# A change to a kernel

A Trainium2 kernel in raw Bass. Each change is traced through the code before it is run; then its result is given, and at the end why.

## The inputs

From the reference program:

~~~python
D_MODEL = 1024
BATCH = 1
SEQ = 256
DEPTH = 1
HEAD_DIM = 128
H_DELTA = D_MODEL // HEAD_DIM
DK_DELTA = HEAD_DIM
DV_DELTA = HEAD_DIM
CONV_WIDTH = 4
CHUNK = 64
H_DIFF = D_MODEL // HEAD_DIM
DH_DIFF = HEAD_DIM // 2
DV_DIFF = HEAD_DIM
Q_BLOCK = 128
N_BUCKETS = 32
MAX_DISTANCE = 128
N_EXPERTS = 32
TOP_K = 4
D_FF = D_MODEL
SWIGLU_LIMIT = 7.0
SWIGLU_ALPHA = 1.702
EXPERT_BLOCK = 256
EPS = 1e-6
W_DELTA_QK = H_DELTA * DK_DELTA
W_DELTA_V = H_DELTA * DV_DELTA
W_DIFF_QK = H_DIFF * 2 * DH_DIFF
W_DIFF_V = H_DIFF * DV_DIFF
CONV_CH = 2 * W_DELTA_QK + W_DELTA_V
IN_SPLITS = (W_DELTA_QK, W_DELTA_QK, W_DELTA_V, W_DELTA_V, H_DELTA, H_DELTA,
             W_DIFF_QK, W_DIFF_QK, W_DIFF_V, D_MODEL, D_MODEL)
D_IN = sum(IN_SPLITS)
kernel_name = 'hybrid_gdn_diffattn_moe_block'
_drawn_inputs = setup_inputs
def setup_inputs(seed: int = 0) -> dict:
    key = jax.random.key(seed)
    ks = jax.random.split(key, 24)
    def nrm(k, shape, scale):
        return scale * jax.random.normal(k, shape, jnp.float32)
    dt = jnp.exp(jax.random.uniform(ks[5], (DEPTH, H_DELTA), jnp.float32, math.log(1e-3), math.log(1e-1)))
    return {
        'x': nrm(ks[0], (BATCH, SEQ, D_MODEL), 1.0),
        'g_mix': 1.0 + nrm(ks[1], (DEPTH, D_MODEL), 0.02),
        'w_in': nrm(ks[2], (DEPTH, D_MODEL, D_IN), D_MODEL ** -0.5),
        'b_gate': nrm(ks[3], (DEPTH, 2, D_MODEL), 0.1),
        'conv_w': nrm(ks[4], (DEPTH, CONV_WIDTH, CONV_CH), CONV_WIDTH ** -0.5),
        'a_log': jnp.log(jax.random.uniform(ks[6], (DEPTH, H_DELTA), jnp.float32, 1.0, 16.0)),
        'dt_bias': dt + jnp.log(-jnp.expm1(-dt)),
        'g_delta_out': 1.0 + nrm(ks[7], (DEPTH, DV_DELTA), 0.02),
        'q_norm': 1.0 + nrm(ks[8], (DEPTH, DH_DIFF), 0.02),
        'k_norm': 1.0 + nrm(ks[9], (DEPTH, DH_DIFF), 0.02),
        'lambda_q1': nrm(ks[10], (DEPTH, DH_DIFF), 0.1),
        'lambda_k1': nrm(ks[11], (DEPTH, DH_DIFF), 0.1),
        'lambda_q2': nrm(ks[12], (DEPTH, DH_DIFF), 0.1),
        'lambda_k2': nrm(ks[13], (DEPTH, DH_DIFF), 0.1),
        'g_subln': 1.0 + nrm(ks[14], (DEPTH, DV_DIFF), 0.02),
        'rel_bias': nrm(ks[15], (N_BUCKETS, H_DIFF), 0.5),
        'w_o': nrm(ks[16], (DEPTH, D_MODEL, D_MODEL), D_MODEL ** -0.5),
        'g_ffn': 1.0 + nrm(ks[17], (DEPTH, D_MODEL), 0.02),
        'w_router': nrm(ks[18], (DEPTH, D_MODEL, N_EXPERTS), D_MODEL ** -0.5),
        'b_router': nrm(ks[19], (DEPTH, N_EXPERTS), 0.01),
        'w_up': nrm(ks[20], (DEPTH, N_EXPERTS, D_MODEL, 2 * D_FF), D_MODEL ** -0.5),
        'b_up': nrm(ks[21], (DEPTH, N_EXPERTS, 2 * D_FF), 0.02),
        'w_down': nrm(ks[22], (DEPTH, N_EXPERTS, D_FF, D_MODEL), D_FF ** -0.5),
        'b_down': nrm(ks[23], (DEPTH, N_EXPERTS, D_MODEL), 0.02),
    }
def setup_inputs(seed=0):
    import zlib
    import numpy as np
    out = dict(_drawn_inputs(seed))
    spreads = {}
    factors = {'lambda_q1': 5.385, 'b_up': 5.65, 'b_down': 6.483, 'g_delta_out': 3.145}
    for name, (base, spread) in spreads.items():
        noise = np.random.default_rng([zlib.crc32(name.encode()), seed]).standard_normal(out[name].shape)
        drawn = base * np.exp(spread * noise) if base else spread * noise
        out[name] = __import__('jax').numpy.asarray(drawn.astype(out[name].dtype))
    for name, factor in factors.items():
        out[name] = (out[name] * factor).astype(out[name].dtype)
    return out
~~~

## The kernel

This version passes the check below. Parts that the changes do not touch are left out, as marked.

~~~python
import math
from contextlib import ExitStack
import concourse.bass as bass
import numpy as np
from concourse import mybir
F32 = mybir.dt.float32
BF16 = mybir.dt.bfloat16
I32 = mybir.dt.int32
U32 = mybir.dt.uint32
ALU = mybir.AluOpType
ACT = mybir.ActivationFunctionType
AX_X = mybir.AxisListType.X
# ... lines 13 to 28 left out
def block_kernel(nc, x, g_mix, w_in, b_gate, conv_w, a_log, dt_bias, g_delta_out, q_norm, k_norm,
                 lambda_q1, lambda_k1, lambda_q2, lambda_k2, g_subln, rel_bias, w_o, g_ffn,
                 w_router, b_router, w_up, b_up, w_down, b_down, out):
    _, T, D = x.shape
    NB = T // P
    KC = D // P
    H = D // P
# ... lines 36 to 86 left out
    after = {}
# ... lines 88 to 90 left out
    put(1, ("vt", 0))
    put(2, ("nr", 1), ("vt", 1))
# ... lines 93 to 101 left out
    put(17, ("yt", 0), ("ktd", 0))
# ... lines 103 to 107 left out
    put(23, ("yt", 1))
    put(24, ("o0",))
    put(25, ("qs",))
# ... lines 111 to 129 left out
        after[i].sort(key=lambda it: {"aw": 0, "a2": 0, "grow": 1, "a1": 3}.get(it[0], 2))
# ... lines 131 to 148 left out
    USES_A = {"kq", "kt", "vt", "n2", "y1", "y2", "y3", "yt", "s1", "o0", "ks", "qs", "o1"}
    nA = {it: i for i, it in enumerate([it for it in sched if it[0] in USES_A])}
# ... lines 151 to 153 left out
    with ctx:
# ... lines 155 to 157 left out
        def sem(name):
            return ctx.enter_context(nc.semaphore(name))
# ... lines 160 to 188 left out
        Vp = heads_of(ring[:, 1, 0:2 * D])
# ... lines 190 to 193 left out
        kend = ring[:, 7, 2 * D:3 * D].rearrange("p (h j) -> p h j", h=H)
        S1 = ring[:, 7, 3 * D:].rearrange("p (h j) -> p h j", h=H)
        Y2 = [S1, kend]
# ... lines 197 to 238 left out
        OA_h = heads_of(buf_b[:, :])
# ... lines 240 to 245 left out
        psA = pb[:, 2:4, :].rearrange("p b (h j) -> p (b h) j", h=4)
# ... lines 247 to 251 left out
        m_dram = nc.dram_tensor("m_blocks", [64, 1024], F32)
        t_dram = nc.dram_tensor("t_blocks", [64, 1024], F32)
        at = [0]
        def small(n=16):
            at[0] += n
            return sm[:, at[0] - n:at[0]]
        def small_bh():
            return small(16).rearrange("p (b h) -> p b h", b=2)
        ba_a, beta, t1, t2, gg, gc, egc, bhat, kinv, qeps, so, rsd, odss, oss = (small_bh() for _ in range(14))
        kx, kw, ow, ox = (small_bh() for _ in range(4))
        kdec, negc, dtb, alog = (small(8) for _ in range(4))
        qs_, ks_, rq, rk, tq, tk = (small(32) for _ in range(6))
        ss, rr, rt2, lamc, lamv = small(2), small(2), small(2), small(2), small(4)
        mx, nmx, es, ers = (small(8).rearrange("p (i c) -> p i c", i=2) for _ in range(4))
        maxc, nrnd = small(1), small(1)
        gffn_pairs = small(8)
        ssx = small(4).rearrange("p (i b) -> p i b", i=2)
        ssp = small(4).rearrange("p (b n) -> p b n", b=2)
        conv_c = par[:, 0:96].rearrange("p (w t) -> p w t", w=4)
        gmix_c, gffn_c, qkn_c = par[:, 96:104], par[:, 104:112], small(1)
        kn_c = small(1)
        moe, moe2 = buf_a, buf_b
        xg = moe[:, 0:512].rearrange("p (c s) -> p c s", c=8)
        glu, lin = moe[:, 512:1024], moe[:, 1024:1536]
        sgm = moe[:, 1536:2048]
        act = lin
        xgt = sgm
        actT = moe2[:, 0:512].rearrange("p (j h s) -> p j h s", j=4, h=2)
        ys = moe2[:, 0:512]
        GT = moe2[:, 512:768]
        selg = moe2[:, 768:1024].rearrange("p (b s) -> p b s", b=2)
        sel = plan[:, 0:128].rearrange("p (b s) -> p b s", b=2)
        posm = plan[:, 128:448].rearrange("p (b c) -> p b c", b=2)
        gate4 = plan[:, 448:768].rearrange("p (b c) -> p b c", b=2)
        oh4 = late[:, 0:256].rearrange("p (b j e) -> p b j e", b=2, j=4)
        lg = late[:, 256:320].rearrange("p (b e) -> p b e", b=2)
        gat = late[:, 320:384].rearrange("p (b e) -> p b e", b=2)
        top8 = late[:, 384:400].rearrange("p (b e) -> p b e", b=2)
        idx8 = late[:, 400:416].rearrange("p (b e) -> p b e", b=2)
        wtop = late[:, 432:440].rearrange("p (b e) -> p b e", b=2)
        s4, t4 = late[:, 440:442], late[:, 442:444]
        chob = late[:, 448:480].bitcast(BF16).rearrange("p (b e) -> p b e", b=2)
        x1T = hT
        idx_u = idx8.bitcast(U32)
        s_x = [sem(f"x_half_loaded_{i}") for i in range(2)]
        s_par, s_small, s_rbld, s_wba = sem("params_loaded"), sem("small_and_lambdas_loaded"), sem("rel_bias_loaded"), sem("wba_loaded")
        s_rows = sem("gain_rows_loaded")
        s_gmx = sem("g_mix_loaded")
        s_piece = [sem(f"w_loaded_{i}") for i in range(3)]
        s_q = {q: sem(f"w_quarter_loaded_{q}") for q in ("B11", "B22", "B21")}
        s_tb, s_t3b, s_t, s_t3 = sem("growing_sum_begun"), sem("third_sum_begun"), sem("first_sum_added"), sem("third_sum_added")
        s_pool, s_dve, s_act = sem("pool_chain"), sem("dve_chain"), sem("act_chain")
        s_const = sem("identity_then_constants_built")
        s_bupld, s_bup, s_bgst = sem("b_up_loaded"), sem("b_up_split"), sem("b_up_terms_placed")
        s_t5st, s_t5 = sem("t5_rows_stored"), sem("t5_bias_loaded")
        s_ss, s_tr, s_xT, s_hT = sem("row_squares"), sem("transposes_done"), sem("scaled_xT_blocks_ready"), sem("hT_halves_then_their_sums_ready")
        s_w0, s_w1 = [sem(f"first_tile_half_loaded_{i}") for i in range(2)], sem("second_tile_then_own_line_loaded")
        s_rr = sem("rr_ready_then_turned_then_copied")
        s_ptr, s_parc = sem("g_mix_then_params_transposed"), sem("params_ready")
        s_pj, s_pjf = sem("projections_done"), sem("projections_taken")
        s_cf, s_tadd = sem("group_results_ready"), sem("quarter_added_by_vector")
        s_conv, s_sig, s_silu = sem("conv_done"), sem("conv_tanh_done"), sem("silu_done")
        s_sq, s_nmm = sem("norm_squares_ready"), sem("norm_sums_done")
        s_bap, s_bact, s_bdve = sem("beta_a_projected"), sem("beta_a_act_steps"), sem("beta_a_dve_steps")
        s_ug, s_gcp, s_gc, s_grow = sem("g_ready"), sem("gc_summed"), sem("gc_ready"), sem("gc_rows_turned")
        s_kdd, s_kda, s_dif, s_dex = sem("kdec_difference_then_key_factors"), sem("kdec_ready"), sem("decay_difference"), sem("decay_ready")
        s_psA, s_psAf = sem("psA_steps_done"), sem("psA_steps_taken")
        s_psB, s_psBf = sem("psB_steps_done"), sem("psB_steps_taken")
        s_mst, s_m32, s_tc = sem("m_stored"), sem("m_blocks_loaded_then_inverse_stored"), sem("inverse_blocks_ready")
        s_t0 = [sem(f"inverse_loaded_{b}") for b in range(NB)]
        s_off, s_s0 = sem("t0_zeroed_then_inverse_begun_then_m_diagonal_cleared"), sem("s0_ready")
        s_var, s_root = sem("variance_ready"), sem("inverse_root_ready")
        s_bar = sem("beta_a_rows_summed_then_copied")
        s_nrow, s_nt = sem("norm_rows_copied"), sem("norm_rows_turned_then_taken")
        s_sqp, s_red = sem("qd_kd_squared"), sem("qd_kd_reduced")
        s_kds = sem("kd_scaled")
        s_lam = sem("lambda_ready")
        s_lg, s_nm, s_ex = sem("logits_done"), sem("row_max_ready"), sem("exp_done")
        s_aw, s_atr, s_aT = sem("attn_weights_ready"), sem("attn_transposed"), sem("attnT_ready")
        s_od, s_ode = sem("attn_output_done"), sem("attn_output_taken")
        s_oap, s_oar = sem("oa_squared"), sem("oa_reduced")
        s_gs, s_gm, s_gd = sem("gate_tanh_done"), sem("gate_product_done"), sem("oa_factor_then_scaled_then_gain_product_done")
        s_mix, s_mtr, s_mixT = sem("mix_ready"), sem("mix_transposed"), sem("mixT_ready")
        s_wo, s_x1 = sem("w_o_product_done"), sem("x1_ready")
        s_lr, s_top, s_tex, s_cho = sem("router_logits_done"), sem("top_values_ready"), sem("top_exp_done"), sem("choice_ready")
        s_cs, s_plan = sem("positions_summed"), sem("route_plan_ready")
        s_ml, s_bdn, s_wrt = sem("moe_params_loaded"), sem("b_down_loaded"), sem("router_scaled")
        s_xtr1, s_x1T, s_xTl, s_zero, s_gpad = sem("x1_transposed"), sem("x1T_ready"), sem("last_x1T_quarters_ready"), sem("moe_tiles_zeroed"), sem("padded_gates_ready")
        s_sst = sem("x1_half_squares")
        s_x1q, s_xtrq = sem("last_x1_quarters_ready"), sem("last_x1_quarters_transposed")
        s_slab = [sem(f"slab_loaded_{i}") for i in range(PERIOD)]
        s_sused = sem("slabs_used")
        s_upb = sem("last_up_second_columns_loaded")
        s_dna = sem("last_but_one_down_second_half_loaded")
        s_dnb = [sem(f"last_down_row_{j}_loaded") for j in (2, 3)]
        s_sel, s_sele, s_selg = sem("token_selection_ready"), sem("bias_selection_ready"), sem("gate_selection_ready")
        s_gath0 = sem("first_half_of_first_tokens_gathered")
        s_gath, s_xgt, s_xtr = sem("tokens_gathered"), sem("gathered_rows_taken"), sem("gathered_transposed")
        s_xg, s_up0, s_up, s_glu, s_lin = sem("token_halves_ready"), sem("up_first_half_done"), sem("up_done"), sem("glu_ready"), sem("lin_ready")
        s_sgm, s_actv, s_actr, s_actT = sem("swiglu_sigmoid_done"), sem("act_ready"), sem("act_transposed"), sem("actT_ready")
        s_dn, s_ys, s_gtr, s_GT, s_comb = sem("down_done"), sem("ys_ready"), sem("gates_then_their_selections_transposed"), sem("GT_ready"), sem("expert_combined")
        s_mdve = sem("moe_dve_chain")
        s_fin, s_res, s_resa, s_out = sem("all_experts_summed"), sem("result_ready"), sem("result_ready_act"), sem("result_stored")
        block = ctx.enter_context(nc.Block())
        win = w_in[0]
        def w_piece(n):
            c = GROUPS[n // 2] + 512 * (n % 2)
            return win[:, c:c + 512].rearrange("(k p) n -> p k n", p=P)
        def w_quarter(g, q):
            k, n = q if g == Z else (int(q in ("B21", "B22")), int(q in ("B11", "B21")))
            return win[4 * P * k:4 * P * k + 4 * P, GROUPS[3 + g] + 512 * n:GROUPS[3 + g] + 512 * n + 512].rearrange("(k p) n -> p k n", p=P)
        def quarter_at(g, q):
            return quarter(g, q).rearrange("p (k n) -> p k n", k=4)
        def w_o_at(n, k):
            i, half = W_O_PLACES[(n, k)]
            return ring[:, i, 2 * D * half:2 * D * half + 2 * D].rearrange("p (k n) -> p k n", k=4)
        def w_o_quarter(n, k):
            return w_o[0][4 * P * k:4 * P * k + 4 * P, 512 * n:512 * n + 512].rearrange("(k p) n -> p k n", p=P)
        Z_LOADED, W_O_LOADED = {0: (2, 64), 1: (0, 80)}, {0: (1, 80), 1: (2, 96)}
        def turn_of(g):
            return SEVEN.index(g) + 1
        def results(g, n):
            return 5 * (turn_of(g) - 1) + n
        def group_out(g, k):
            b, n_ = OUTS[k]
            if g >= GA:
                return gate_out[k]
            return (qdt, kdt, vd, gz)[g][:, b, 512 * n_:512 * n_ + 512]
        def piece_at(n):
            return ring[:, w_place(n), :].rearrange("p (k n) -> p k n", n=512)
        def piece_count(n):
# ... lines 383 to 387 left out
        def _(sp):
# ... lines 389 to 403 left out
            def load(s):
                m = s % PERIOD
                if s == PERIOD - 1:
                    sp.dma_start(slot(s)[:, 2 * D:4 * D], slab(s)[:, 2 * D:4 * D]).then_inc(s_dnb[0], 16)
                    sp.sem_inc(s_dnb[1], 16)
# ... lines 409 to 418 left out
                else:
                    sp.dma_start(slot(s), slab(s)).then_inc(s_slab[m], 16)
                    if m == LAST_UP % PERIOD:
                        sp.sem_inc(s_upb, 16)
                    elif m == NEXT_DOWN % PERIOD:
                        sp.sem_inc(s_dna, 16)
                    elif m == LAST_DOWN % PERIOD:
                        sp.sem_inc(s_dnb[0], 16)
                        sp.sem_inc(s_dnb[1], 16)
            def front_dead(i):
                if i <= 1:
                    sp.wait_ge(s_psAf, nA[("o1",)] + 1)
                elif i == 2:
                    sp.wait_ge(s_psAf, nA[("o1",)] + 1)
# ... lines 433 to 482 left out
            sp.wait_ge(s_psAf, nA[("kq", 1, 1)] + 1)
# ... lines 484 to 570 left out
            def refill(j, r, e):
# ... lines 572 to 584 left out
                if j == LAST_UP % PERIOD:
                    sp.sem_inc(s_upb, 16)
                elif j == NEXT_DOWN % PERIOD:
                    sp.sem_inc(s_dna, 16)
                elif j == LAST_DOWN % PERIOD:
                    sp.sem_inc(s_dnb[0], 16)
                    sp.sem_inc(s_dnb[1], 16)
# ... lines 592 to 616 left out
        def _(pool):
# ... lines 618 to 641 left out
            pool.sem_inc(s_const, 1)
# ... lines 643 to 661 left out
            pool.sem_inc(s_bup, 1)
# ... lines 663 to 665 left out
            pool.sem_inc(s_off, 1)
# ... lines 667 to 686 left out
                pool.dma_start(quarter_at(g, "T3"), w_quarter(g, "B22"), accum_op=ALU.add).then_inc(s_t3, 16)
            pool.wait_ge(s_mst, 16 * 8)
            for b in range(NB):
                for d in range(4):
                    ins = pool.memset(Mt[32 * d:32 * d + 32, b, :, 32 * d:32 * d + 32], 0.0)
            ins.then_inc(s_off, 1)
            pool.wait_ge(s_off, 3)
            first_sum(KD)
            third_sum(KD)
            first_sum(VD)
            third_sum(VD)
            first_sum(GA)
            pool.wait_ge(s_psA, nA[("y3", 1)] + 1)
            pool.dma_start(gbias, b_gate.to_broadcast([P, 2, D])).then_inc(s_ml, 16)
            third_sum(GA)
            first_sum(GB)
            third_sum(GB)
            pool.wait_ge(s_mtr, 4)
            link(pool.memset(ys, 0.0))
            pool.memset(selg, 0.0).then_inc(s_zero, 1)
            for n_ in range(2):
                pool.dma_start(ys[64 * n_:64 * n_ + E, :], b_down[0][:, 512 * n_:512 * n_ + 512]).then_inc(s_bdn, 16)
        @block.scalar
        def _(act_e):
            sc = nc.scalar
            n = [0]
            def link(ins):
                n[0] += 1
                ins.then_inc(s_act, 1)
                act_e.wait_ge(s_act, n[0])
            act_e.dma_start(rows2[0:8, :], g_mix[0:1].rearrange("a (t p) -> (a t) p", p=P)).then_inc(s_gmx, 16)
            act_e.dma_start(par_rows[0:96, :], conv_w[0].rearrange("w (t p) -> (w t) p", p=P)).then_inc(s_par, 16)
            act_e.dma_start(rows2[8:16, :], g_ffn[0:1].rearrange("a (t p) -> (a t) p", p=P)).then_inc(s_par, 16)
            for i, src in enumerate((q_norm, k_norm)):
                for m in range(2):
                    act_e.dma_start(rows2[16 + i:17 + i, 64 * m:64 * m + 64], src[0:1, :]).then_inc(s_par, 16)
            act_e.wait_ge(s_const, 1)
            sc.activation(maxc, ident[:, 0:1], ACT.Sqrt)
            for i in range(2):
                act_e.wait_ge(s_x[i], 16)
                for b in range(NB):
                    sc.activation(xsq[:, b, 512 * i:512 * i + 512], xt[:, b, 512 * i:512 * i + 512], ACT.Square, accum_out=ssx[:, i, b:b + 1]).then_inc(s_ss, 1)
            def root(name, y, w):
                act_e.wait_ge(s_var, ROOTS.index(name) + 1)
                sc.activation(y, w, ACT.Sqrt).then_inc(s_root, 1)
            root("x", rr, rt2)
            act_e.wait_ge(s_rr, 2)
            sc.copy(rr_rows, pb[:, 7, P:P + T]).then_inc(s_rr, 1)
            def tok2(ap):
                return ap.rearrange("p (b j) -> p b j", b=2)
            def silu_out(t):
                return vT[:, t - 16, :].rearrange("p (b j) -> p b j", b=2) if t >= 16 else kqT[:, t % 8, :, t // 8, :]
            def conv_tanh(t):
                act_e.wait_ge(s_conv, t + 1)
                if t >= 3:
                    act_e.wait_ge(s_silu, t - 2)
                sc.activation(sg[:, t % 3, :], acc[:, t % 3, :], ACT.Tanh).then_inc(s_sig, 1)
            def square(t):
                act_e.wait_ge(s_silu, t + 1)
                if t >= 4:
                    act_e.wait_ge(s_nmm, t - 3)
                sc.activation(tok2(sqb[:, t % 4, :]), silu_out(t), ACT.Square).then_inc(s_sq, 1)
# ... lines 749 to 759 stand in the diff
            def take_turned_weights(h):
                act_e.wait_ge(s_atr, h + 1)
                if h >= 2:
                    act_e.wait_ge(s_od, h - 1)
                sc.copy(aT[h % 2], pb[:, 6, 0:3 * P].rearrange("p (k q) -> p k q", k=3)).then_inc(s_aT, 1)
            COPIED = {"P5": 0, "P1": 2, "P6": 3}
            USED = {"P3": 0, "P2": 1, "P4": 2}
            LAST_USED = {"P6": 0, "P3": 1, "P2": 2, "P4": 3}
            def use(g, k):
                b, n_ = OUTS[k]
                cols = slice(512 * n_, 512 * n_ + 512)
                if g == VD:
                    return
                act_e.wait_ge(s_cf, results(g, k + 2))
                if g == KD and k == 0:
                    act_e.wait_ge(s_red, 1)
                if g == KD:
                    sc.activation(sq_c[:, b, cols], group_out(g, k), ACT.Square).then_inc(s_sqp, 1)
                else:
                    sc.activation(gate_out[k], gate_out[k], ACT.Tanh, scale=0.5).then_inc(s_gs, 1)
            for it in sched:
                if it[0] == "tile":
                    t = it[1]
                    if t >= NRAW:
                        act_e.wait_ge(s_pj, t + 1)
                        act_e.wait_ge(s_pjf, t)
                        if t >= 3:
                            act_e.wait_ge(s_conv, t - 2)
                        sc.copy(raw[:, t % 3, :], pb[:, t % 2, 0:T]).then_inc(s_pjf, 1)
                    if t >= 1:
                        conv_tanh(t - 1)
                    if 2 <= t < 18:
# ... lines 792 to 805 stand in the diff
                        ins = sc.copy(ba_rows[b], pb[64 * b:64 * b + 2 * H, 6, 0:P])
                    ins.then_inc(s_bar, 1)
                elif it[0] == "nc":
                    act_e.wait_ge(s_nmm, 8 * it[1] + 8)
                    for b in range(NB):
                        ins = sc.copy(norm_rows[it[1]][b], pb[64 * b:64 * b + H, 7 - it[1], 0:P])
                    ins.then_inc(s_nrow, 1)
                elif it[0] == "bt":
                    act_e.wait_ge(s_bap, 1)
                    act_e.wait_ge(s_small, 16 * 6)
                    sc.activation(alog, alog, ACT.Exp)
                    sc.activation(t1, pb[:, 6, 384:416].rearrange("p (b n) -> p b n", b=2)[:, :, 0:H], ACT.Exp, scale=-1.0).then_inc(s_bact, 1)
                    act_e.wait_ge(s_bdve, 1)
                    link(sc.activation(t2, t2, ACT.Exp, scale=-1.0))
                    sc.activation(t2, t2, ACT.Ln, bias=1.0).then_inc(s_bact, 1)
                    act_e.wait_ge(s_lam, 1)
                    sc.activation(lamv[:, 0:2], lamv[:, 0:2], ACT.Exp).then_inc(s_lam, 1)
                elif it[0] == "gc":
                    act_e.wait_ge(s_gc, 1)
                    sc.activation(egc, gc, ACT.Exp).then_inc(s_bact, 1)
                elif it[0] == "E":
                    act_e.wait_ge(s_kdd, 1)
                    sc.activation(kdec, kdec, ACT.Exp).then_inc(s_kda, 1)
                    for b in range(NB):
                        act_e.wait_ge(s_dif, b + 1)
                        sc.activation(EP[:, b], EP[:, b], ACT.Exp).then_inc(s_dex, 1)
                elif it == ("nr", 0):
                    root("k", kinv, kw)
                elif it[0] == "nq":
                    root("qd", rq, tq)
                elif it[0] == "nk":
                    root("kd", rk, tk)
                elif it[0] == "os":
                    act_e.wait_ge(s_psAf, nA[(("o0",), ("o1",))[it[1]]] + 1)
                    sc.activation(S0[:, it[1]], OA_h[:, it[1]], ACT.Square).then_inc(s_oap, 1)
                elif it[0] == "osum":
                    root("oa", so, ow)
                elif it[0] == "osc":
                    act_e.wait_ge(s_gd, 1)
                    for h in range(H):
                        ins = sc.activation(OA_h[:, it[1], h], OA_h[:, it[1], h], ACT.Copy, scale=so[:, it[1], h:h + 1])
                    ins.then_inc(s_gd, 1)
                elif it[0] == "odn":
                    root(f"od{it[1]}", rsd[:, :, it[1]:it[2]], ow[:, :, it[1]:it[2]])
                elif it[0] == "a2":
                    take_turned_weights(it[1])
                elif it[0] == "n2":
                    takeA(it, Mt[:, it[1]])
                elif it[0] == "y2":
                    takeA(it, Y2[it[1]])
                elif it[0] == "s1":
                    takeA(it, S1)
                elif it[0] == "o0":
                    act_e.wait_ge(s_psB, 4)
                    takeA(it, OA_h[:, 0])
                elif it[0] == "qt":
                    b = it[1]
                    act_e.wait_ge(s_psB, nB[it] + 1)
                    sc.copy(atq[:, :, b * P:(b + 1) * P], psB).then_inc(s_psBf, 1)
                elif it[0] == "u":
                    _, g, name = it
                    if g not in SEVEN:
                        b, n_, hf = name
# ... lines 869 to 875 left out
                        elif hf:
                            if i >= 2:
                                act_e.wait_ge(s_gm, i - 1)
                            sc.activation(tmpg[i % 2], src, ACT.Tanh, scale=0.5)
# ... lines 880 to 883 left out
                    if name in COPIED and g < GA:
                        act_e.wait_ge(s_pj, done[(g, name)])
                        if name == "P5" and g == VD:
                            act_e.wait_ge(s_psA, nA[("vt", 1)] + 1)
# ... lines 888 to 923 left out
            def root_of_squares(b):
                act_e.wait_ge(s_var, ROOTS.index(f"r{b}") + 1)
                act_e.wait_ge(s_sst, 2 * b + 2)
                sc.activation(rt2[:, b:b + 1], ssp[:, b, 1:2], ACT.Sqrt, bias=ss[:, b:b + 1], scale=1.0 / D).then_inc(s_root, 1)
# ... lines 928 to 951 left out
            with act_e.Fori(0, nr) as r:
                with act_e.Fori(0, E) as e:
                    k = r * E + e
                    take_rows(k + 1)
                    for n_ in range(2):
                        act_e.wait_ge(s_glu, 2 * k + n_ + 3)
                        sc.activation(sgm[:, 256 * n_:256 * n_ + 256], glu[:, 256 * n_:256 * n_ + 256], ACT.Sigmoid, scale=ALPHA).then_inc(s_sgm, 1)
# ... lines 959 to 973 left out
        def _(dve):
# ... lines 975 to 998 left out
            dve.sem_inc(s_rr, 1)
# ... lines 1000 to 1012 left out
            dve.sem_inc(s_parc, 1)
# ... lines 1014 to 1017 left out
                return ap.rearrange("p (b j) -> p b j", b=2)
            def conv(t):
                if 0 < t < NRAW:
                    take_raw_tile(t)
                dve.wait_ge(s_pjf, t + 1)
                if t >= 3:
                    dve.wait_ge(s_silu, t - 2)
                a, src = acc[:, t % 3, :], raw[:, t % 3, :]
                tap = t ^ 8 if t < 16 else t
                link(v.tensor_scalar(a, src, conv_c[:, 3, tap:tap + 1], None, ALU.mult))
                for d in (1, 2, 3):
                    ins = v.scalar_tensor_tensor(out=a[:, d:], in0=src[:, 0:T - d], scalar=conv_c[:, 3 - d, tap:tap + 1], in1=a[:, d:], op0=ALU.mult, op1=ALU.add)
                    if d < 3:
                        link(ins)
                ins.then_inc(s_conv, 1)
                dve.wait_ge(s_conv, t + 1)
            def silu(t):
                dve.wait_ge(s_sig, t + 1)
                v.scalar_tensor_tensor(out=silu_out(t), in0=tok2(sg[:, t % 3, :]), scalar=1.0, in1=tok2(acc[:, t % 3, :]), op0=ALU.add, op1=ALU.mult).then_inc(s_silu, 1)
            def takeA(it):
                dve.wait_ge(s_psA, nA[it] + 1)
            def gate_product(g, k):
                b, n_ = OUTS[k]
                cols = slice(512 * n_, 512 * n_ + 512)
                dve.wait_ge(s_gs, 4 * (g - GA) + k + 1)
                src = gate_out[k]
                if g < GB:
                    v.scalar_tensor_tensor(out=gz[:, b, cols], in0=src, scalar=1.0, in1=gz[:, b, cols], op0=ALU.add, op1=ALU.mult).then_inc(s_gm, 1)
                else:
                    link(v.scalar_tensor_tensor(out=OD[:, b, cols], in0=src, scalar=1.0, in1=OD[:, b, cols], op0=ALU.add, op1=ALU.mult))
                    v.tensor_tensor(OD[:, b, cols], OD[:, b, cols], OA[:, b, cols], ALU.add).then_inc(s_mix, 1)
                    dve.sem_inc(s_gm, 1)
            def gate_bias(g, k):
                return gbias[:, g - GA, 512 * OUTS[k][1]:512 * OUTS[k][1] + 512]
            def take_with_bias(g, name, k):
                if g == GB:
                    dve.wait_ge(s_gm, 4 + k + 1)
                v.tensor_tensor(gate_out[k], pb[:, BANKS[g][name], :], gate_bias(g, k), ALU.add).then_inc(s_pjf, 1)
            def grow(g, q):
                dve.wait_ge(s_pj, done[(g, "P5" if q == "B22" else "P6")])
                dve.wait_ge(s_q[q], 16 * turn_of(g))
                v.tensor_tensor(quarter(g, "T"), quarter(g, "T"), quarter(g, q), ALU.add).then_inc(s_tadd, 1)
            def results_step(g, name):
                src = pb[:, BANKS[g][name], :]
                c22, c12, c11, c21 = (group_out(g, k) for k in range(4))
                dve.wait_ge(s_pj, done[(g, name)])
                if name == "P7":
                    dve.wait_ge(s_pjf, taken[(g, "P5")])
                    v.tensor_tensor(c22, c22, src, ALU.subtract).then_inc(s_cf, 1)
                elif name == "P6":
                    dve.wait_ge(s_cf, results(g, 1))
                    if g < GA:
                        dve.wait_ge(s_pjf, taken[(g, "P6")])
                    v.tensor_tensor(c22, c22, src if g >= GA else c21, ALU.subtract).then_inc(s_cf, 1)
                    if g >= GA:
                        if g == GB:
                            dve.wait_ge(s_gm, 8)
                        v.tensor_tensor(c12, gate_bias(g, 1), src, ALU.subtract)
                        link(v.tensor_tensor(c21, gate_bias(g, 3), src, ALU.add))
                elif name == "P3":
                    v.tensor_tensor(c12, src, c12 if g >= GA else c21, ALU.add if g >= GA else ALU.subtract).then_inc(s_cf, 1)
                elif name == "P2":
                    dve.wait_ge(s_pjf, taken[(g, "P1")])
# ... lines 1081 to 1086 stand in the diff
                    if it[1] >= 1:
                        silu(it[1] - 1)
                    if it[1] == 6:
                        dve.wait_ge(s_hT, 2)
                        link(v.tensor_tensor(SA1, A21, A22, ALU.subtract))
                    elif it[1] == 9:
                        link(v.tensor_tensor(SA2, SA1, A11, ALU.subtract))
                    elif it[1] == 12:
                        v.tensor_tensor(SA3, A11, A21, ALU.subtract)
                    elif it[1] == 15:
                        v.tensor_tensor(SA4, A12, SA2, ALU.add).then_inc(s_hT, 1)
                elif it[0] == "bt":
                    dve.wait_ge(s_bact, 1)
                    link(v.tensor_scalar(beta, t1, 1.0, None, ALU.add))
                    link(v.reciprocal(beta, beta))
                    psa = pb[:, 6, 384:416].rearrange("p (b n) -> p b n", b=2)[:, :, H:2 * H]
                    link(v.tensor_tensor(ba_a, psa, dtb[:, None, :].to_broadcast([P, NB, H]), ALU.add))
                    v.scalar_tensor_tensor(out=t2, in0=ba_a, scalar=-1.0, in1=ba_a, op0=ALU.mult, op1=ALU.max).then_inc(s_bdve, 1)
                    dve.wait_ge(s_small, 16 * 6)
                    link(v.tensor_tensor(lamrow[:, 0, :], lamrow[:, 0, :], lamrow[:, 1, :], ALU.mult))
                    link(v.tensor_tensor(lamrow[:, 2, :], lamrow[:, 2, :], lamrow[:, 3, :], ALU.mult))
                    v.tensor_reduce(lamv[:, 0:1], lamrow[:, 0, :], AX_X, ALU.add)
                    v.tensor_reduce(lamv[:, 1:2], lamrow[:, 2, :], AX_X, ALU.add).then_inc(s_lam, 1)
                    dve.wait_ge(s_bact, 2)
                    link(v.scalar_tensor_tensor(out=gg, in0=ba_a, scalar=0.0, in1=t2, op0=ALU.max, op1=ALU.add))
                    v.scalar_tensor_tensor(out=gg, in0=gg, scalar=-1.0, in1=alog[:, None, :].to_broadcast([P, NB, H]), op0=ALU.mult, op1=ALU.mult).then_inc(s_ug, 1)
                    dve.wait_ge(s_lam, 2)
                    link(v.tensor_tensor(lamc[:, 0:1], lamv[:, 1:2], lamv[:, 0:1], ALU.subtract))
                    link(v.tensor_scalar(lamc[:, 0:1], lamc[:, 0:1], -LAM_INIT, None, ALU.add))
                elif it[0] == "gc":
                    dve.wait_ge(s_gcp, 1)
                    v.tensor_copy(gc, pb[:, 6, 416:432].rearrange("p (b h) -> p b h", b=2)).then_inc(s_gc, 1)
                elif it[0] == "E":
                    dve.wait_ge(s_bact, 3)
                    dve.wait_ge(s_gc, 1)
                    v.tensor_scalar(negc, egc[:, 1, :], -1.0, None, ALU.mult)
# ... lines 1123 to 1129 stand in the diff
                        ins.then_inc(s_dif, 1)
                elif it == ("nr", 0):
                    dve.wait_ge(s_nt, 1)
                    link(v.tensor_scalar(kx, pb[:, 7, 432:448].rearrange("p (b h) -> p b h", b=2), EPS, None, ALU.add))
                    link(v.reciprocal(kw, kx))
# ... lines 1135 to 1141 stand in the diff
                    dve.wait_ge(s_nt, 2)
                    v.tensor_scalar(qeps, pb[:, 6, 432:448].rearrange("p (b h) -> p b h", b=2), EPS, P * EPS, ALU.add, ALU.mult).then_inc(s_nt, 1)
                elif it[0] == "kq":
                    _, b, hf = it
                    takeA(it)
                    dve.wait_ge(s_dex, 2)
                    for i in range(4):
                        h = 4 * hf + i
                        ins = v.scalar_tensor_tensor(out=Mt[:, b, h], in0=psA2[:, i, 0], scalar=bhat[:, b, h:h + 1], in1=EP[:, b, h], op0=ALU.mult, op1=ALU.mult)
                    link(ins)
# ... lines 1152 to 1157 stand in the diff
                    for c in range(it[1], it[2]):
                        m_, k_ = 31 - c, c + 1
                        w = tmp32[:, 0:m_ * k_].rearrange("p (r s) -> p r s", s=k_)
                        link(v.tensor_tensor(w, M32[:, c, c + 1:32, None].to_broadcast([64, m_, k_]), Tc[:, c:c + 1, 0:k_].to_broadcast([64, m_, k_]), ALU.mult))
                        ins = v.tensor_tensor(Tc[:, c + 1:32, 0:k_], Tc[:, c + 1:32, 0:k_], w, ALU.subtract)
                        if c < 30:
                            link(ins)
                        else:
                            ins.then_inc(s_tc, 1)
                elif it == ("n2", 0):
                    for b in range(NB):
                        dve.wait_ge(s_t0[b], 16 * 4)
                        ins = v.transpose(S0[:, b].rearrange("p h j -> p (h j)"), T0[:, b].rearrange("p h j -> p (h j)"))
                    ins.then_inc(s_s0, 1)
                elif it[0] in ("y1", "y3"):
                    takeA(it)
                    v.tensor_tensor(Vp[:, it[1]], Vp[:, it[1]], psA, ALU.subtract if it[0] == "y1" else ALU.add).then_inc(s_psAf, 1)
                elif it[0] == "ks":
                    takeA(it)
                    for h in range(H):
                        ins = v.scalar_tensor_tensor(out=Vp[:, 1, h], in0=psA[:, h], scalar=negc[:, h:h + 1], in1=Vp[:, 1, h], op0=ALU.mult, op1=ALU.add)
                    ins.then_inc(s_psAf, 1)
                elif it[0] == "o1":
                    takeA(it)
                    v.tensor_tensor(OA_h[:, 1], OA_h[:, 1], psA, ALU.add).then_inc(s_psAf, 1)
                elif it[0] == "nq":
                    dve.wait_ge(s_sqp, 4)
                    v.tensor_reduce(qs_, buf_c[:, :].rearrange("p (g d) -> p g d", d=64), AX_X, ALU.add).then_inc(s_red, 1)
                    dve.wait_ge(s_red, 1)
                    link(v.tensor_scalar(qs_, qs_, 64.0 * EPS, None, ALU.add))
                    roots("qd", rq, qs_, tq)
                elif it[0] == "nk":
                    dve.wait_ge(s_sqp, 8)
                    v.tensor_reduce(ks_, buf_c[:, :].rearrange("p (g d) -> p g d", d=64), AX_X, ALU.add).then_inc(s_red, 1)
                    dve.wait_ge(s_red, 2)
                    link(v.tensor_scalar(ks_, ks_, 64.0 * EPS, None, ALU.add))
                    roots("kd", rk, ks_, tk)
                    for b in range(NB):
                        kv = kdt[:, b, :].rearrange("p (g d) -> p g d", d=64)
                        v.tensor_tensor(kv, kv, rk[:, 16 * b:16 * b + 16, None].to_broadcast([P, 16, 64]), ALU.mult).then_inc(s_kds, 1)
                elif it[0] == "ktd":
                    b = it[1]
                    dve.wait_ge(s_psB, nB[it] + 1)
                    v.tensor_scalar(atk[:, :, b * P:(b + 1) * P], psB, qkn_c, None, ALU.mult).then_inc(s_psBf, 1)
                elif it[0] == "os":
                    dve.wait_ge(s_oap, it[1] + 1)
                    v.tensor_reduce(oss[:, it[1], :], S0[:, it[1]], AX_X, ALU.add).then_inc(s_oar, 1)
                elif it[0] == "osum":
                    dve.wait_ge(s_oar, 2)
                    link(v.scalar_tensor_tensor(out=oss, in0=oss, scalar=1.0 / P, in1=qeps, op0=ALU.mult, op1=ALU.add))
                    roots("oa", so, oss, ow)
                    dve.sem_inc(s_gd, 1)
                elif it[0] == "odn":
                    lo, hi = it[1], it[2]
                    part = odss[:, :, lo:hi]
                    dve.wait_ge(s_ode, hi)
                    link(v.tensor_scalar(part, part, 1.0 / P, EPS, ALU.mult, ALU.add))
                    roots(f"od{lo}", rsd[:, :, lo:hi], part, ow[:, :, lo:hi])
                    if lo == 0:
                        dve.wait_ge(s_bup, 1)
                    for b in range(NB):
                        for h in range(lo, hi):
                            ins = v.scalar_tensor_tensor(out=OD_h[:, b, h], in0=OD_h[:, b, h], scalar=rsd[:, b, h:h + 1], in1=gsubr, op0=ALU.mult, op1=ALU.mult)
                    link(ins)
                elif it[0] == "oag":
                    dve.wait_ge(s_gd, 3)
                    for b in range(NB):
                        ins = v.tensor_tensor(OA_h[:, b], OA_h[:, b], gdor[:, None, :].to_broadcast([P, H, P]), ALU.mult)
# ... lines 1226 to 1339 left out
            def select(col):
                for b in range(NB):
                    v.tensor_scalar(sel[:, b, :], iota_s[:, 0:SLOTS], posm[:, b, col], rr[:, b:b + 1], ALU.is_equal, ALU.mult).then_inc(s_sel, 1)
# ... lines 1343 to 1360 left out
            for s_ in (s_glu, s_lin, s_actT):
                dve.sem_inc(s_, 2)
# ... lines 1363 to 1368 left out
            dve.sem_inc(s_ys, 1)
# ... lines 1370 to 1406 left out
        def _(pe):
# ... lines 1408 to 1440 left out
            def startA(it):
                if nA[it]:
                    pe.wait_ge(s_psAf, nA[it])
            def heads(it, lhs, rhs):
                startA(it)
                for h in range(H):
                    ins = mm(psA[:, h], lhs(h), rhs(h), start=True, stop=True)
                ins.then_inc(s_psA, 1)
            for it in sched:
# ... lines 1450 to 1472 left out
                elif it[0] == "u":
# ... lines 1474 to 1505 left out
                    elif name == "P1":
                        if g == GA:
                            pe.wait_ge(s_psAf, nA[("o1",)] + 1)
# ... lines 1509 to 1579 left out
                elif it[0] == "kq":
                    _, b, hf = it
                    startA(it)
                    if b == 0 and hf == 0:
                        pe.wait_ge(s_dif, NB)
# ... lines 1585 to 1588 left out
                    ins.then_inc(s_psA, 1)
                elif it[0] == "kt":
                    startA(it)
                    for h in range(H):
                        ins = nc.tensor.transpose(psA[:, h], kqT[:, h, 0, 0, :], ident)
                    ins.then_inc(s_psA, 1)
                elif it[0] == "vt":
# ... lines 1596 to 1598 left out
                    for h in range(H):
                        ins = nc.tensor.transpose(psA[:, h], vT[:, h, b * P:(b + 1) * P], ident)
                    ins.then_inc(s_psA, 1)
# ... lines 1602 to 1606 left out
                elif it[0] in ("y1", "y2"):
                    b = it[1]
                    heads(it, lambda h: Mt[:, b, h], lambda h: Vp[:, b, h])
# ... lines 1610 to 1612 left out
                elif it[0] == "yt":
                    b = it[1]
                    pe.wait_ge(s_s0, 1)
                    heads(it, lambda h: S0[:, b, h], lambda h: Vp[:, b, h])
                elif it[0] == "s1":
                    heads(it, lambda h: kend[:, h], lambda h: Vp[:, 0, h])
                elif it[0] == "o0":
                    heads(it, lambda h: EP[:, 0, h], lambda h: Vp[:, 0, h])
                elif it[0] == "ks":
                    heads(it, lambda h: kqT[:, h, 1, 0, :], lambda h: S1[:, h])
                elif it[0] == "qs":
                    heads(it, lambda h: kqT[:, h, 1, 1, :], lambda h: S1[:, h])
                elif it[0] == "o1":
                    heads(it, lambda h: EP[:, 1, h], lambda h: Vp[:, 1, h])
                elif it[0] in ("qt", "ktd"):
# ... lines 1628 to 1637 left out
                    ins.then_inc(s_psB, 1)
# ... lines 1639 to 1784 left out
            def expert(k, half, arrived, last):
# ... lines 1786 to 1792 left out
                for c, n_ in UP_ORDER:
# ... lines 1794 to 1807 left out
                    if last and (c, n_) == (1, 1):
                        pe.wait_ge(s_xg, 2 * k + 2)
                        pe.sem_inc(s_gath, 1)
                        pe.wait_ge(s_ys, k + 1)
                        combine().then_inc(s_comb, 1)
                    elif last and (c, n_) == (3, 1):
                        pe.wait_ge(s_xgt, k + 3)
                        pe.sem_inc(s_xtr, 2)
# ... lines 1816 to 1878 left out
~~~

## The check

Each version is built for the chip and then run in the instruction-level simulator with its race detector on. The run must end, and the outputs must be finite and agree with the reference within bounds. A version can fail by a data race, a semaphore race, a deadlock, NaN or inf, wrong values, a read of memory that it has not written, or a refusal by the build. The simulator fills memory that was never written with NaN and refuses most reads of bytes that still belong to an earlier tile.

## Change 1, to the kernel above

~~~diff
--- before.py
+++ after.py
@@ -749,11 +749,6 @@
             def takeA(it, dst, src=psA):
                 act_e.wait_ge(s_psA, nA[it] + 1)
                 sc.copy(dst, src).then_inc(s_psAf, 1)
-            def per_head(it, dst, col):
-                act_e.wait_ge(s_psA, nA[it] + 1)
-                for h in range(H):
-                    ins = sc.activation(dst[:, h], psA[:, h], ACT.Copy, scale=col[:, h:h + 1])
-                ins.then_inc(s_psAf, 1)
             def mix_taken(b, n_):
                 act_e.wait_ge(s_mtr, 2 * b + n_ + 1)
                 sc.copy(mixT[:, 4 * n_:4 * n_ + 4, b * P:(b + 1) * P], pb[:, 6 + n_, :].rearrange("p (c t) -> p c t", c=4)).then_inc(s_mixT, 1)
@@ -792,14 +787,6 @@
                         square(t - 2)
                 elif it[0] == "kt":
                     conv_tanh(23)
-                    act_e.wait_ge(s_kdd, 2)
-                    per_head(it, kend, kdec)
-                elif it[0] == "vt":
-                    per_head(it, Vp[:, it[1]], kinv[:, it[1], :])
-                elif it[0] == "yt":
-                    per_head(it, Vp[:, it[1]], bhat[:, it[1], :])
-                elif it[0] == "qs":
-                    per_head(it, OA_h[:, 1], egc[:, 1, :])
                 elif it[0] == "ba":
                     act_e.wait_ge(s_bar, 1)
                     for b in range(NB):
@@ -1081,6 +1068,11 @@
                     v.tensor_tensor(c11, src, c11, ALU.add).then_inc(s_cf, 1)
                 elif name == "P4":
                     v.tensor_tensor(c21, src, c21, ALU.add).then_inc(s_cf, 1)
+            def per_head(it, dst, col):
+                dve.wait_ge(s_psA, nA[it] + 1)
+                for h in range(H):
+                    ins = v.tensor_scalar(dst[:, h], psA[:, h], col[:, h:h + 1], None, ALU.mult)
+                ins.then_inc(s_psAf, 1)
             for it in sched:
                 if it[0] == "tile":
                     conv(it[1])
@@ -1123,7 +1115,6 @@
                     dve.wait_ge(s_grow, 1)
                     dve.wait_ge(s_const, 2)
                     link(v.tensor_tensor(kdec, psG[:, 0:H, P - 1], gc[:, 0, :], ALU.subtract))
-                    dve.sem_inc(s_kdd, 1)
                     for b in range(NB):
                         for h in range(H):
                             ins = v.scalar_tensor_tensor(out=EP[:, b, h], in0=psG[:, b * H + h], scalar=gc[:, b, h:h + 1], in1=negm, op0=ALU.subtract, op1=ALU.add)
@@ -1135,7 +1126,6 @@
                     link(v.tensor_tensor(bhat, beta, kw, ALU.mult))
                     roots("k", kinv, kx, kw)
                     link(v.tensor_tensor(kinv, kinv, kx, ALU.mult))
-                    dve.sem_inc(s_kdd, 1)
                 elif it[0] == "grow":
                     grow(it[1], it[2])
                 elif it == ("nr", 1):
@@ -1152,6 +1142,15 @@
                     v.tensor_tensor(EP[:, b, 4 * hf:4 * hf + 4], EP[:, b, 4 * hf:4 * hf + 4], psA2[:, :, 1], ALU.mult).then_inc(s_psAf, 1)
                 elif it[0] == "kt":
                     silu(23)
+                    dve.wait_ge(s_kda, 1)
+                    per_head(it, kend, kdec)
+                elif it[0] == "vt":
+                    per_head(it, Vp[:, it[1]], kinv[:, it[1], :])
+                elif it[0] == "yt":
+                    per_head(it, Vp[:, it[1]], bhat[:, it[1], :])
+                elif it[0] == "qs":
+                    dve.wait_ge(s_psB, 4)
+                    per_head(it, OA_h[:, 1], egc[:, 1, :])
                 elif it[0] == "sb":
                     dve.wait_ge(s_m32, 16)
                     dve.wait_ge(s_off, 2)
~~~

### Trace

1. Hunks in order.
 - Scalar queue: the helper `per_head` goes. It waits on `s_psA`, reads psA (banks 2-3) and increments `s_psAf`.
 - Scalar queue: the branches `kt` (after `conv_tanh(23)`), `vt`, `yt`, `qs` lose their `per_head` calls, and `kt` loses `act_e.wait_ge(s_kdd, 2)`.
 - Vector queue: a new `per_head` with `v.tensor_scalar(..., ALU.mult)`, same wait and increment.
 - Vector `E`: `dve.sem_inc(s_kdd, 1)` goes, after the link on kdec.
 - Vector `("nr", 0)`: `dve.sem_inc(s_kdd, 1)` goes, after the link on kinv.
 - Vector `kt`, `vt`, `yt`, `qs`: calls are added, with waits `s_kda >= 1` at `kt` and `s_psB >= 4` at `qs`.

2. Operand legality. `psA[:, h]` is one PSUM input, `col[:, h:h + 1]` is a [P, 1] scalar from `small`, and the outputs kend, Vp and OA_h[:, 1] are views of `ring` and `buf_b`. By the Trainium skill's PSUM page, VectorE may read PSUM and may take one tensor input from it. The multiply is a plain elementwise operation. This closes.

3. Count of `s_psAf`. Each `per_head` gave one increment on its last head and still does, so `pe.wait_ge(s_psAf, nA[it])` meets the same totals. The steps in psA remain chained by `startA`: the next start waits for the previous take, whichever engine made it. The total is unchanged.

4. Are the factor columns complete when Vector reads them?
 - kinv: `link(v.tensor_tensor(kinv, kinv, kx, ALU.mult))` waits for completion on the Vector queue. bhat is linked before `roots`.
 - egc: Scalar writes it with `.then_inc(s_bact, 1)`, and Vector's `E` has `dve.wait_ge(s_bact, 3)`.
 - kdec: Vector writes the difference, Scalar is to apply Exp in place with `.then_inc(s_kda, 1)`, and `kt` now waits on `s_kda >= 1`.
 The last wait is the right one if Scalar reaches that Exp. That depends on the next step.

5. The two removed increments. Which waits went with them? The `kt` wait `act_e.wait_ge(s_kdd, 2)` went. The Scalar `E` branch lies outside every hunk and still reads:
 `act_e.wait_ge(s_kdd, 1)`
 `sc.activation(kdec, kdec, ACT.Exp).then_inc(s_kda, 1)`.
 Does anything still raise `s_kdd`? In the version before, `E` on Vector raised it by 1 after the difference and `nr 0` by 1 after the key factors. The semaphore's label, "kdec_difference_then_key_factors", names just these two, and the old thresholds 1 and 2 match them. Both lines carry a minus sign, and no added line contains `s_kdd`. The `link` on the kdec subtraction raises the Vector chain semaphore, not `s_kdd`. No other printed line increments it. Some stretches are left out, but the label and the two thresholds leave no role for a third increment.

6. Values by hand. `s_kdd` starts at 0. Vector at `E` finishes the kdec subtraction, value still 0; it then issues the 16 EP differences, so `s_dif` reaches 2. Scalar at `E` waits for `s_kdd >= 1` and sees 0. The Exp on kdec does not run, `s_kda` stays 0, and `sc.activation(EP[:, b], ...)` behind it on that queue is never reached, so `s_dex` stays 0.

7. Who else stops? Vector at `kq` has `dve.wait_ge(s_dex, 2)`, and `kt` has `dve.wait_ge(s_kda, 1)`; neither can pass. Scalar cannot be released by Vector, since Vector holds no increment of `s_kdd` any more. TensorE then waits for `s_psAf` at the step after the first untaken one. The stop does not depend on timing: every schedule has `E` on the Scalar queue.

8. Remaining places, briefly. `qs` writes OA_h[:, 1] after `dve.wait_ge(s_psB, 4)`, the guard Scalar uses before `o0` for the same buffer. `o1` reads that slice on Vector after `takeA(it)`; `startA` makes `o1` on TensorE wait for the `qs` take, so the write is complete before the read. `ks` writes Vp[:, 1] behind the same chain. `y1` follows `vt` through the same counter. The exact contents of `ring[:, 1]` before the first `vt` depend on left-out lines; the wait on psA there is the one Scalar had.

9. Weighing. The moved arithmetic is legal, and the printed chains order its accesses. The certain fault is Scalar's leftover `act_e.wait_ge(s_kdd, 1)` with both of its increments removed. It blocks Scalar at `E`, then Vector and TensorE. The forecast is a hang, with no output reached.

Verdict before the run: it deadlocks (chance of passing: 3 in 100).

### Result

The version deadlocked.

~~~text
DeadlockException: Deadlock detected!
simulate(): machine quiescent with 16 timeline(s) still parked — deadlock:
  core 0 I-1640: parked on SemWait { wait: SyncWait { sync_type: semaphore, id: 138, ant_name: Some("projections_taken"), wait_mode: sem_ge_imm, wait_value: Some(12), wait_reg: None }, receive_overhead_ns: 11 }
  core 0 I-2955: parked on SemWait { wait: SyncWait { sync_type: semaphore, id: 138, ant_name: Some("projections_taken"), wait_mode: sem_ge_imm, wait_value: Some(12), wait_reg: None }, receive_overhead_ns: 12 }
  core 0 I-75: parked on SemWait { wait: SyncWait { sync_type: semaphore, id: 137, ant_name: Some("projections_done"), wait_mode: sem_ge_imm, wait_value: Some(16), wait_reg: None }, receive_overhead_ns: 0 }
  core 0 I-807: parked on SemWait { wait: SyncWait { sync_type: semaphore, id: 161, ant_name: Some("m_stored"), wait_mode: sem_ge_imm, wait_value: Some(128), wait_reg: None }, receive_overhead_ns: 35 }
[cut]
~~~

## Trying a fix

Steps 5 and 6 found it: Scalar's `E` still waits for `s_kdd >= 1`, with no increment left. The cut message shows "projections_taken" stuck below 12, "projections_done" below 16 and "m_stored" below 128: likely tile 11's copy stands behind `E`. Restore the `E` increment; 2 is no longer awaited.

~~~diff
--- before.py
+++ after.py
@@ -1116,4 +1116,5 @@
                     dve.wait_ge(s_const, 2)
                     link(v.tensor_tensor(kdec, psG[:, 0:H, P - 1], gc[:, 0, :], ALU.subtract))
+                    dve.sem_inc(s_kdd, 1)
                     for b in range(NB):
                         for h in range(H):
~~~

The increment follows the completed subtraction, so Scalar's Exp runs, then raises `s_kda` for Vector at `kt`. The second increment can stay out: kinv is linked on Vector, and the old Scalar wait for 2 proves `nr 0` precedes `kt`, or its root would have deadlocked. The `s_psAf` totals still agree. The remaining risk is a race in left-out lines, where Scalar's queue order or a removed wait protected a buffer that Vector now writes. Chance of passing: 80 in 100.

The patched version passed the check.

The run confirms that one restored increment ends the deadlock, and that the moved takes pass under the race detector; the patched version was not run on a chip. It cures the fault, with the one ordering edge that the Exp needs, and gives up no part of the move. That the old wait "proves `nr 0` precedes `kt`" leans on the left-out body of `roots`. The label of `s_kdd` still names "key_factors", a stale name to mend.

## Why change 1 failed

The rule comes from the code: a wait for at least 1 on a semaphore that starts at 0 needs an increment that can reach it. Before the change, `dve.sem_inc(s_kdd, 1)` behind the linked subtraction in Vector's `E` supplied it, and so also ordered the in-place Exp after the difference. A chip would hang too: the Trainium skill's page on hangs names unsatisfiable semaphore waits as a cause.

The trace in hindsight. The forecast of a deadlock was right. Step 5 decided it by pairing the removed increments with the wait left in Scalar's `E`; it inferred, past left-out lines, that nothing else raises `s_kdd`, and the repair's single increment supports that.

Step 7 likely misplaces the secondary stops: "TensorE then waits for `s_psAf`", with Vector held at `kq` and `kt`. Two of the four printed waits are on `projections_taken` at 12, which fits Vector in `conv(11)` and a second queue starved of Scalar's raw copies. The stop at `E` is unaffected.

The patched version's pass settles the doubts on the moved arithmetic and the `qs` write for the simulator.

To carry over. When a change deletes increments of a semaphore, as a move between engines often does, list every remaining wait on that semaphore, including those in branches outside the diff, and check that each threshold can still be reached.
